# A change to a kernel

A Trainium2 kernel in raw Bass. Each change is traced through the code before it is run; then its result is given, and at the end why.

## The inputs

From the reference program:

~~~python
D_MODEL = 2048
BATCH = 1
SEQ = 512
DEPTH = 1
DEC_BATCH = 8
DEC_SEQ = 1
PAST_LEN = 4096
PAGE_SIZE = 128
MIX_WIDTH = D_MODEL
W_LRU = MIX_WIDTH // 2
LRU_HEADS = 8
LRU_HD = W_LRU // LRU_HEADS
CONV_W = 4
LRU_C = 8.0
W_POOL = MIX_WIDTH - W_LRU
POOL_WINDOWS = (2, 4, 8, 16)
POOL_GROUPS = len(POOL_WINDOWS)
POOL_GD = W_POOL // POOL_GROUPS
POOL_BUF = max(POOL_WINDOWS) - 1
D_FF = 4 * D_MODEL
EPS = 1e-6
kernel_name = "hymba_rglru_pool_decode_step"
_drawn_inputs = setup_inputs
def setup_inputs(seed: int = 0) -> dict:
    key = jax.random.key(seed)
    ks = jax.random.split(key, 24)
    f32 = jnp.float32
    nrm = lambda k, s, sc: jax.random.normal(k, s, f32) * sc
    a0 = jax.random.uniform(ks[10], (DEPTH, W_LRU), f32, 0.9, 0.999)
    base = a0 ** (1.0 / LRU_C)
    lru_lambda = jnp.log(base) - jnp.log1p(-base)
    return {
        "x_prompt": nrm(ks[0], (BATCH, SEQ, D_MODEL), 1.0),
        "x_sample": nrm(ks[1], (DEC_BATCH, DEC_SEQ, D_MODEL), 1.0),
        "state_lru_h": nrm(ks[2], (DEPTH, DEC_BATCH, W_LRU), 0.5),
        "state_conv": nrm(ks[3], (DEPTH, DEC_BATCH, CONV_W - 1, W_LRU), 1.0),
        "state_pool": nrm(ks[4], (DEPTH, DEC_BATCH, POOL_BUF, W_POOL), 1.0),
        "norm_mix_g": 1.0 + nrm(ks[5], (DEPTH, D_MODEL), 0.02),
        "w_in": nrm(ks[6], (DEPTH, D_MODEL, 2 * W_LRU + W_POOL), D_MODEL ** -0.5),
        "conv_w": nrm(ks[7], (DEPTH, CONV_W, W_LRU), CONV_W ** -0.5),
        "conv_b": nrm(ks[8], (DEPTH, W_LRU), 0.01),
        "w_rg_a": nrm(ks[9], (DEPTH, LRU_HEADS, LRU_HD, LRU_HD), LRU_HD ** -0.5),
        "b_rg_a": nrm(ks[11], (DEPTH, W_LRU), 0.01),
        "w_rg_x": nrm(ks[12], (DEPTH, LRU_HEADS, LRU_HD, LRU_HD), LRU_HD ** -0.5),
        "b_rg_x": nrm(ks[13], (DEPTH, W_LRU), 0.01),
        "lru_lambda": lru_lambda,
        "w_pool": nrm(ks[14], (DEPTH, POOL_GROUPS, POOL_GD, POOL_GD), POOL_GD ** -0.5),
        "pool_scale": 0.5 + nrm(ks[15], (DEPTH, W_POOL), 0.05),
        "w_out": nrm(ks[16], (DEPTH, MIX_WIDTH, D_MODEL), MIX_WIDTH ** -0.5),
        "norm_mlp_g": 1.0 + nrm(ks[17], (DEPTH, D_MODEL), 0.02),
        "w_up": nrm(ks[18], (DEPTH, D_MODEL, D_FF), D_MODEL ** -0.5),
        "w_down": nrm(ks[19], (DEPTH, D_FF, D_MODEL), D_FF ** -0.5),
        "norm_final_g": 1.0 + nrm(ks[20], (D_MODEL,), 0.02),
    }
def setup_inputs(seed=0):
    import zlib
    import numpy as np
    out = dict(_drawn_inputs(seed))
    spreads = {}
    factors = {'b_rg_a': 23.486, 'b_rg_x': 8.0, 'norm_mlp_g': 3.25, 'norm_final_g': 8.248}
    for name, (base, spread) in spreads.items():
        noise = np.random.default_rng([zlib.crc32(name.encode()), seed]).standard_normal(out[name].shape)
        drawn = base * np.exp(spread * noise) if base else spread * noise
        out[name] = __import__('jax').numpy.asarray(drawn.astype(out[name].dtype))
    for name, factor in factors.items():
        out[name] = (out[name] * factor).astype(out[name].dtype)
    return out
~~~

## The kernel

This version passes the check below. Parts that the changes do not touch are left out, as marked.

~~~python
from contextlib import ExitStack
import concourse.bass as bass
from concourse import mybir
F32 = mybir.dt.float32
F32R = mybir.dt.float32r
ALU = mybir.AluOpType
ACT = mybir.ActivationFunctionType
AX_X = mybir.AxisListType.X
P = 128
D = 2048
KC = D // P
PROMPT = 512
SAMPLES = 8
TOK = PROMPT + SAMPLES
HALF = TOK // 2
W_LRU = 1024
HEADS = W_LRU // P
CONV_W = 4
WINDOWS = (2, 4, 8, 16)
POOL_BUF = 15
GROUPS = 4
EPS = 1e-6
UNIT = 2 * 256
RING = 4
PAIR_UNITS = 8
IN_PAIRS, OUT_PAIRS = 12, 8
HALF_COLS = PROMPT // 2
FF = 8192
KP = KC // 2
UP_PAIRS = FF // 256
DOWN_KP = FF // 256
PRODUCTS, FORMS = 7, 7
SLOTS, D_RING, WINDOW = 3, 3, 8
A11, S3, A12, A22, S1, S2, S4 = range(FORMS)
PRODUCT_FORM = (A11, S1, A12, S3, S4, S2, A22)
BANK_A, BANK_C, BANK_B, BANK_D = range(4)
PRODUCT_BANK = (BANK_A, BANK_B, BANK_A, BANK_C, BANK_B, BANK_D, BANK_C)
PRODUCT_OPENS = (True, True, False, True, False, True, False)
SEGMENTS = [(n, 0, n) for n in range(1, OUT_PAIRS)]
SEGMENTS += [(0, 0, KP // 2), (0, KP // 2, KP)]
SEGMENTS += [(n, 8 * g + n, min(8 * g + n + 8, DOWN_KP)) for g in range(4) for n in range(OUT_PAIRS) if g + n]
D_UNITS = [(seg, kp) for seg, (_, first, end) in enumerate(SEGMENTS) for kp in range(first, end)]
FIRST_USE, LAST_USE = {}, {}
for _u, (_seg, _kp) in enumerate(D_UNITS):
    FIRST_USE.setdefault(_kp, _u)
    LAST_USE[_kp] = _u
SEG_END = {_seg: _u for _u, (_seg, _) in enumerate(D_UNITS)}
FIRST_SEG = {_n: min(_s for _s, _x in enumerate(SEGMENTS) if _x[0] == _n) for _n in range(OUT_PAIRS)}
X2_SEG = len(SEGMENTS) - 3 * OUT_PAIRS
LAST_SEG = len(SEGMENTS) - OUT_PAIRS
def down_buf(seg):
    return seg % 2
def turn_at(kp):
    return max(FIRST_USE[kp] - 4, D_RING - 1 + kp)
H_HIGH_AT, H_LOW_AT, WORK_AT, Y_HIGH_AT, Y_LOW_AT = (n * KC * TOK * 4 for n in range(5))
W_AT = 5 * KC * TOK * 4
AUX_AT = W_AT + 3 * RING * UNIT * 4
LAST_AT = AUX_AT + 3 * UNIT * 4
ARENA = LAST_AT + (1 + SAMPLES + 3 + SAMPLES + POOL_BUF + SAMPLES) * HEADS * 4
FORM_SET = FORMS * HALF * 4
PAIR_BYTES = 2 * TOK * 4
STAGE_AT = 6 * 2 * FORM_SET
FREE_Y = 2 * FORM_SET
SQRT_2_OVER_PI = 0.7978845608028654
GELU_CUBIC = 0.044715
EXT = 3 + TOK + CONV_W * SAMPLES + 1
EXT_S = 3 + TOK
CONV = EXT_S + CONV_W * (SAMPLES - 1) + 1
PEXT = POOL_BUF + TOK + (POOL_BUF + 1) * SAMPLES
PEXT_S = POOL_BUF + TOK
ROWS_OF = {}
_at = 0
for _name, _n in (("g_mix", KC), ("g_mlp", KC), ("g_final", KC), ("conv_w", CONV_W * HEADS), ("conv_b", HEADS),
                  ("b_a", HEADS), ("b_x", HEADS), ("lam", HEADS), ("pool_scale", HEADS)):
    ROWS_OF[_name] = _at
    _at += _n
VECTORS = _at
ST_LRU, ST_CONV = 0, SAMPLES * HEADS
ST_POOL = ST_CONV + SAMPLES * 3 * HEADS
ST_COLS = ST_POOL + SAMPLES * POOL_BUF * HEADS
class Order:
    def __init__(self, eng, sem):
        self.eng, self.sem, self.count, self.shift = eng, sem, 0, 0
    def mark(self, ins):
        ins.then_inc(self.sem, 1)
        self.count += 1
    def settle(self):
        self.eng.wait_ge(self.sem, self.shift + self.count)
    def enter(self, turn, per_turn):
        self.saved, self.base, self.per_turn = self.shift, self.count, per_turn
        self.shift = self.shift + turn * per_turn
    def leave(self, turns):
        assert self.count - self.base == self.per_turn, (self.count - self.base, self.per_turn)
        self.shift, self.count = self.saved, self.base + turns * self.per_turn
def build(nc, x_prompt, x_sample, state_lru_h, state_conv, state_pool, norm_mix_g, w_in, conv_w, conv_b,
# ... lines 96 to 98 left out
    with ExitStack() as ctx:
        def sb(name, shape, dt=F32):
            return ctx.enter_context(nc.sbuf_tensor(name, shape, dt))
        def sem(name):
            return ctx.enter_context(nc.semaphore(name))
        sb("arena", [P, ARENA // 4])
        arena_at = nc.sbuf_base - ARENA
        def at_byte(name, offset, shape, dt=F32):
            return nc.alloc_sbuf_tensor_at(name, shape, dt, offset=arena_at + offset)
        h_high = at_byte("h_high", H_HIGH_AT, [P, KC, TOK], F32R)
        h_low = at_byte("h_low", H_LOW_AT, [P, KC, TOK], F32R)
# ... lines 110 to 120 left out
        pool_last = at_byte("pool_last", LAST_AT + (4 + 2 * SAMPLES) * HEADS * 4, [P, POOL_BUF + SAMPLES, HEADS])
        x2 = [at_byte(f"x2_{b}", STAGE_AT + b * PAIR_BYTES, [P, 2, TOK]) for b in range(2)]
        blocks = at_byte("blocks", STAGE_AT + 2 * PAIR_BYTES, [P, 4, HALF])
        sums = at_byte("sums", AUX_AT + 2 * UNIT * 4, [P, 3, HALF])
        sets = [at_byte(f"forms{o}", o * 2 * FORM_SET, [P, 2, FORMS, HALF], F32R) for o in range(6)]
        late_high, late_low = (at_byte(f"forms67_{part}", at, [P, 2, FORMS, HALF], F32R)
                               for part, at in (("high", Y_HIGH_AT), ("low", Y_LOW_AT)))
        s_high = [v[:, 0] for v in sets] + [late_high[:, n] for n in range(2)]
        s_low = [v[:, 1] for v in sets] + [late_low[:, n] for n in range(2)]
        even_rows = [at_byte(f"even_rows{b}", at, [P, KP, 256])
                     for b, at in enumerate((Y_HIGH_AT + FREE_Y, W_AT))]
        odd_rows = [at_byte(f"odd_rows{b}", at + KP * 256 * 4, [P, KP, 256])
                    for b, at in enumerate((Y_HIGH_AT + FREE_Y, W_AT))]
        t_sum = at_byte("t_sum", AUX_AT, [P, KP, P])
        slot_at = (Y_LOW_AT + FREE_Y, Y_LOW_AT + FREE_Y + 2 * KP * P * 4, W_AT + 2 * KP * 256 * 4)
        u_high = [at_byte(f"u_high{b}", at, [P, KP, P], F32R) for b, at in enumerate(slot_at)]
        u_low = [at_byte(f"u_low{b}", at + KP * P * 4, [P, KP, P], F32R) for b, at in enumerate(slot_at)]
        parts = at_byte("product_parts", STAGE_AT + 2 * PAIR_BYTES, [P, 4, HALF])
        p1_copy, p5_copy, p57, u2 = (parts[:, n] for n in range(4))
        f_out = [at_byte(f"f_out{b}", STAGE_AT + b * PAIR_BYTES, [P, 4, HALF]) for b in range(2)]
        d_raw = at_byte("d_raw", Y_HIGH_AT + FREE_Y, [P, D_RING, UNIT])
        d_high = at_byte("d_high", Y_HIGH_AT + FREE_Y + D_RING * UNIT * 4, [P, D_RING, 2, 256], F32R)
        d_low = at_byte("d_low", Y_HIGH_AT + FREE_Y + 2 * D_RING * UNIT * 4, [P, D_RING, 2, 256], F32R)
        window_at = [W_AT] + [b * 2 * PAIR_BYTES for b in range(WINDOW - 1)]
        f_high = [at_byte(f"f_high{b}", at, [P, 2, TOK], F32R) for b, at in enumerate(window_at)]
        f_low = [at_byte(f"f_low{b}", at + PAIR_BYTES, [P, 2, TOK], F32R) for b, at in enumerate(window_at)]
        x2_back = [at_byte(f"x2_back{b}", STAGE_AT + b * PAIR_BYTES, [P, 2, TOK]) for b in range(2)]
        resid = at_byte("resid", Y_LOW_AT, [P, KC, TOK])
        rstd = sb("rstd", [P, TOK])
        scratch = sb("scratch", [P, 4, TOK])
        ident = sb("ident", [P, P])
        ones = sb("ones", [P, P])
        vec = sb("vec", [P, P])
        half_bias = sb("half_bias", [P, 2 * HEADS])
        lru_c = sb("lru_c", [P, 2, HEADS])
        tiny = sb("tiny", [P, 4, HEADS])
        xs_t = sb("xs_t", [P, P])
        xs_rows = sb("xs_rows", [P, P])
        inv_count = sb("inv_count", [P, POOL_BUF])
        sumsq = sb("sumsq", [P, 5])
        sq_parts = sb("sq_parts", [P, 4, 4])
        sel = sb("sel", [P, SAMPLES])
        r_final = sb("r_final", [P, 4, 5])
        ps = ctx.enter_context(nc.psum_tensor("ps", [P, 8, 512], F32))
        flat = area[:].rearrange("p k t -> p (k t)")
        x_rows = flat[:, 0:4 * D].rearrange("p (t d) -> p t d", t=4)
        STATE_CHUNKS = 3 + SAMPLES
        state_rows = flat[:, 0:STATE_CHUNKS * P].rearrange("p (n f) -> p n f", n=STATE_CHUNKS)
        at = [0]
        def work(cols):
            at[0] += 2 * cols
            return flat[:, at[0] - 2 * cols:at[0]].rearrange("p (h t) -> p h t", h=2)
        conv_in = work(EXT)
        q = flat[:, 0:2 * TOK].rearrange("p (h t) -> p h t", h=2)
# ... lines 175 to 181 left out
        pooled, head_fix = work(TOK), work(POOL_BUF)
        y_rows = resid[:, :, 0:PROMPT]
        sample_squares = aux_raw[:].rearrange("p (a t) -> p a t", a=4)
        samples_y, samples_out = xs_rows, xs_t
        x_t_dram = nc.dram_tensor("x_t_spill", (KC, P, PROMPT), F32).ap()
        x2_dram = nc.dram_tensor("x2_spill", (OUT_PAIRS, P, 2, TOK), F32).ap()
        f_dram = nc.dram_tensor("f_spill", (DOWN_KP, P, 2, TOK), F32).ap()
# ... lines 189 to 210 left out
        lru_y, y_hi, y_lo = sem("lru_y"), sem("y_hi"), sem("y_lo")
        pooled_ready, pooled_hi, pooled_lo, pool_mm = (sem("pooled_ready"), sem("pooled_hi"), sem("pooled_lo"),
                                                       sem("pool_mm"))
        last_ready, last_t, last_copied = sem("last_ready"), sem("last_t"), sem("last_copied")
        x_back = [sem(f"x_back{b}") for b in range(2)]
        x2_out = [sem(f"x2_out{b}") for b in range(2)]
        pair_evac = sem("pair_evac")
        blocks_ready, sums_ready, out_sq, sq_summed = sem("blocks_ready"), sem("sums_ready"), sem("out_sq"), sem("sq_summed")
        s_hi, s_lo = sem("s_hi"), sem("s_lo")
        rows_in = [[sem(f"{which}_rows_in{b}") for b in range(2)] for which in ("even", "odd")]
        t_ready = {r: sem(f"t_ready{r}") for r in (1, 3, 5, 6)}
        u_hi, u_lo, u_used = sem("u_hi"), sem("u_lo"), sem("u_used")
        p1_copied, p5_copied, p57_ready, u2_ready = sem("p1_copied"), sem("p5_copied"), sem("p57_ready"), sem("u2_ready")
        c11_ready, c_ready, f_relu, f_ready = sem("c11_ready"), sem("c_ready"), sem("f_relu"), sem("f_ready")
        f_out_sent = [sem(f"f_out_sent{b}") for b in range(2)]
        r2_ready = sem("r2_ready")
        d_in = [sem(f"d_in{b}") for b in range(D_RING)]
        d_hi, d_lo, d_used = sem("d_hi"), sem("d_lo"), sem("d_used")
        f_landed = [sem(f"f_landed{b}") for b in range(2)]
        f_hi, f_lo, d_evac = sem("f_hi"), sem("f_lo"), sem("d_evac")
        x2_landed = [sem(f"x2_landed{b}") for b in range(2)]
        f_scaled, x2_added = sem("f_scaled"), sem("x2_added")
        final_sq, final_scaled, final_total = sem("final_sq"), sem("final_scaled"), sem("final_total")
        final_rstd, y_t, y_even, y_odd = sem("final_rstd"), sem("y_t"), sem("y_even"), sem("y_odd")
        y_stored, last_added, samples_sq, samples_ready = (sem("y_stored"), sem("last_added"), sem("samples_sq"),
                                                           sem("samples_ready"))
        states_stored = sem("states_stored")
        def bank(buf, tile):
            return ps[:, 4 * buf + 2 * tile:4 * buf + 2 * tile + 2, 0:HALF]
        def up_block(m, r):
            b = m % 2
            return (even_rows[b][:, :, 0:P], t_sum[:], odd_rows[b][:, :, 0:P], even_rows[b][:, :, P:256],
                    odd_rows[b][:, :, P:256], t_sum[:], odd_rows[b][:, :, 0:P])[r]
        def halves(v):
            return v.rearrange("p (a t) -> p a t", a=2)
        def column(name, c, step=None):
            return vec[:, bass.ds(ROWS_OF[name] + c, 1)]
        w_in_v = w_in[0].rearrange("(k p) e -> p k e", p=P)
        w_out_v = w_out[0].rearrange("(k p) e -> p k e", p=P)
        w_up_v = w_up[0].rearrange("(u i p) e -> p i u e", p=P, i=2)
        w_down_v = w_down[0].rearrange("(k p) e -> p k e", p=P)
        def pool_group(n):
            return len(WINDOWS) - 1 - n
        def y_row(slot):
            return slot if slot < HEADS else HEADS + 2 * pool_group((slot - HEADS) // 2) + slot % 2
        block = ctx.enter_context(nc.Block())
        @block.sync
        def _(sp):
            def load_x(b):
                sp.dma_start(x_rows[:, :, b * 512:(b + 1) * 512],
                             x_prompt[0, :, b * 512:(b + 1) * 512].rearrange("(t p) d -> p t d", p=P)).then_inc(x_in[b], 16)
# ... lines 262 to 272 left out
            def load(n, j, src, first=False):
                if not first:
                    sp.wait_ge(hi_ready, 8 * n + (j - 3))
                    sp.wait_ge(lo_ready, 8 * n + (j - 3))
                    sp.sem_inc(loads, 1)
                sp.dma_start(raw[:, j % RING, :].rearrange("p (k e) -> p k e", k=2), src).then_inc(raw_in[j % RING], 16)
            def load_heads(i):
                sp.dma_start(aux_raw[:, 0:256].rearrange("p (h e) -> p h e", h=2),
                             w_rg_a[0, bass.ds(2 * i, 2)].rearrange("h p e -> p h e")).then_inc(aux_in, 16)
                sp.dma_start(aux_raw[:, 256:512].rearrange("p (h e) -> p h e", h=2),
                             w_rg_x[0, bass.ds(2 * i, 2)].rearrange("h p e -> p h e")).then_inc(aux_in, 16)
            def load_x_unit(i, j, first=False):
                load(2 * i, j, w_in_v[:, 2 * j:2 * j + 2, bass.ds(256 * i, 256)], first)
            def heads_turn(i, first):
                for j in range(RING + 2 if first else 0, PAIR_UNITS):
                    load_x_unit(i, j)
                if first:
                    sp.wait_ge(small_t, 1)
                else:
                    sp.wait_ge(aux_hi, i)
                    sp.wait_ge(aux_lo, i)
                    sp.sem_inc(loads, 1)
                load_heads(i)
                for j in range(PAIR_UNITS):
                    load(2 * i + 1, j, w_in_v[:, 2 * j:2 * j + 2, bass.ds(W_LRU + 256 * i, 256)])
# ... lines 298 to 318 left out
            with sp.Fori(0, OUT_PAIRS) as o:
                for j in range(PAIR_UNITS):
                    load(IN_PAIRS + o, j, w_out_v[:, y_row(2 * j):y_row(2 * j) + 2, bass.ds(256 * o, 256)])
            for m in range(UP_PAIRS):
                b = m % 2
                for i, rows in enumerate((even_rows, odd_rows)):
# ... lines 325 to 331 left out
                    sp.dma_start(rows[b][:], w_up_v[:, i, :, 256 * m:256 * m + 256]).then_inc(rows_in[i][b], 16)
            for u, (seg, kp) in enumerate(D_UNITS):
                n = SEGMENTS[seg][0]
                if u < D_RING:
                    sp.wait_ge(u_lo, PRODUCTS * (UP_PAIRS - 1))
                else:
                    sp.wait_ge(d_lo, u - D_RING + 1)
                sp.dma_start(d_raw[:, u % D_RING, :].rearrange("p (k e) -> p k e", k=2),
                             w_down_v[:, 2 * kp:2 * kp + 2, 256 * n:256 * n + 256]).then_inc(d_in[u % D_RING], 16)
            for m in range(16):
                c, t = m // 4, m % 4
# ... lines 343 to 348 left out
        def _(pool):
# ... lines 350 to 372 left out
            def load_x2(o):
                pool.dma_start(x2[o % 2][:, :, 0:PROMPT],
                               x_t_dram[2 * o:2 * o + 2].rearrange("k p t -> p k t")).then_inc(x_back[o % 2], 16)
# ... lines 376 to 389 left out
            for o in range(OUT_PAIRS):
                pool.wait_ge(pair_evac, 5 + o)
                pool.dma_start(x2_dram[o], x2[o % 2][:]).then_inc(x2_out[o % 2], 16)
                if o < OUT_PAIRS - 2:
                    pool.wait_ge(blocks_ready, 2 * o + 2)
                    pool.wait_ge(out_sq, o + 1)
                    pool.wait_ge(x2_out[o % 2], 16 * (o // 2 + 1))
                    load_x2(o + 2)
            def load_f(kp):
                pool.wait_ge(f_out_sent[kp % 2], 16 * (kp // 2 + 1))
                pool.dma_start(f_in[kp % 2], f_dram[kp]).then_inc(f_landed[kp % 2], 16)
            for m in range(UP_PAIRS):
                pool.wait_ge(f_ready, m + 1)
                pool.dma_start(f_dram[m], f_out[m % 2][:].rearrange("p (k a) t -> p k (a t)", k=2)).then_inc(f_out_sent[m % 2], 16)
                if m == 8:
                    pool.wait_ge(r2_ready, 1)
                    load_f(0)
                    load_f(1)
            for kp in range(2, DOWN_KP):
                pool.wait_ge(f_hi, kp - 1)
                pool.wait_ge(f_lo, kp - 1)
                load_f(kp)
                n = kp - 2 * KP
                if 0 <= n < OUT_PAIRS:
                    if n < 2:
                        pool.wait_ge(x2_out[n], 16 * (OUT_PAIRS // 2))
                        pool.wait_ge(f_out_sent[n], 16 * (UP_PAIRS // 2))
                    else:
                        pool.wait_ge(x2_added, n - 1)
                    pool.dma_start(x2_back[n % 2][:], x2_dram[n]).then_inc(x2_landed[n % 2], 16)
            pool.wait_ge(states_stored, 16 * (6 + 2 * SAMPLES))
        @block.tensor
        def _(pe):
            def unit(n, j, buf, high, low):
                pe.wait_ge(hi_ready, 8 * n + (j + 1))
                pe.wait_ge(lo_ready, 8 * n + (j + 1))
                s = j % RING
                for kk in range(2):
                    k = 2 * j + kk
                    first, last = k == 0, k == KC - 1
                    for t in range(2):
                        wh, wl = (w[:, s, kk, t * P:(t + 1) * P] for w in (w_high, w_low))
                        for a in range(2):
                            out = ps[:, 4 * buf + 2 * t + a, 0:HALF]
                            pe.matmul(out, wh, high[:, k, a * HALF:(a + 1) * HALF], start=first, stop=False)
                        for a in range(2):
                            out = ps[:, 4 * buf + 2 * t + a, 0:HALF]
                            pe.matmul(out, wh, low[:, k, a * HALF:(a + 1) * HALF], start=False, stop=False)
                        for a in range(2):
                            out = ps[:, 4 * buf + 2 * t + a, 0:HALF]
                            mm = pe.matmul(out, wl, high[:, k, a * HALF:(a + 1) * HALF], start=False, stop=last)
                mm.then_inc(unit_used, 1)
            def split_product(banks, w_col, terms, done):
                for a in range(2):
                    out = ps[:, banks + a, 0:HALF]
                    for m, (slot, col) in enumerate(terms):
                        wh, wl = aux_high[:, col:col + P], aux_low[:, col:col + P]
                        xh = y_high[:, bass.ds(slot, 1), a * HALF:(a + 1) * HALF]
                        xl = y_low[:, bass.ds(slot, 1), a * HALF:(a + 1) * HALF]
                        pe.matmul(out, wh, xh, start=(m == 0), stop=False)
                        pe.matmul(out, wh, xl, start=False, stop=False)
                        mm = pe.matmul(out, wl, xh, start=False, stop=(m == len(terms) - 1))
                if done is not None:
                    mm.then_inc(done, 1)
            def gates(i, h):
                if h == 0:
                    pe.wait_ge(xc_hi, i + 1)
                    pe.wait_ge(xc_lo, i + 1)
                    pe.wait_ge(aux_hi, i + 1)
                    pe.wait_ge(aux_lo, i + 1)
                else:
                    pe.wait_ge(gates_tanh, 4 * i + 2)
                split_product(0, h * P, [(2 * i + h, h * P)], None)
                split_product(2, (2 + h) * P, [(2 * i + h, (2 + h) * P)], gates_mm)
            def pool_product(n):
                pe.wait_ge(pooled_hi, n + 1)
                pe.wait_ge(pooled_lo, n + 1)
                pe.wait_ge(aux_hi, 5 + n)
                pe.wait_ge(aux_lo, 5 + n)
                slots = (HEADS + 2 * n, HEADS + 2 * n + 1)
                for t in range(2):
                    split_product(4 * (n % 2) + 2 * t, None, [(slots[k], k * 256 + t * P) for k in range(2)],
                                  pool_mm if t == 1 else None)
            def turn_x(k):
                if k % 4 == 0:
                    pe.wait_ge(x_in[k // 4], 16)
                if k >= 3:
                    pe.wait_ge(x_staged, k - 2)
                for t in range(4):
                    mm = pe.transpose(ps[:, 4 + k % 3, t * P:(t + 1) * P], x_rows[:, t, k * P:(k + 1) * P], ident[:])
                mm.then_inc(x_t, 1)
# ... lines 481 to 513 left out
            def gate_pair(i, first):
                if first:
                    pe.wait_ge(states_copied, 2)
                    pe.wait_ge(mean_ready, 1)
                else:
                    pe.wait_ge(gate_evac, 2 * i)
                for j in range(PAIR_UNITS):
                    unit(2 * i + 1, j, 1, h_high, h_low)
                    if j == 5:
                        gates(i, 0)
                    if j == 6:
                        gates(i, 1)
# ... lines 526 to 542 left out
            def out_unit(o, j, buf):
                unit(IN_PAIRS + o, j, buf, y_high, y_low)
# ... lines 545 to 567 left out
            def product(m, r):
# ... lines 569 to 582 left out
                if r == 6:
                    pe.wait_ge(p57_ready, m + 1)
                for k in range(KP):
                    if m == 0 and r == 0:
                        pe.wait_ge(s_hi, 2 * k + 2)
# ... lines 588 to 591 left out
                    pe.matmul(out, wh, xl, start=False, stop=False, skip_group_check=True)
                    mm = pe.matmul(out, wl, xh, start=False, stop=(k == KP - 1), skip_group_check=True)
                mm.then_inc(u_used, 1)
            for m in range(UP_PAIRS):
                if m == 1:
                    pe.wait_ge(mean_ready, 2)
                for r in range(PRODUCTS):
                    product(m, r)
                    if m == 0 and r == 2:
# ... lines 601 to 606 left out
                        mm.then_inc(total_ready, 1)
            for u, (seg, kp) in enumerate(D_UNITS):
                n, seg_first, seg_end = SEGMENTS[seg]
                if kp == seg_first:
                    if seg < 2:
                        pe.wait_ge(c_ready, UP_PAIRS - 1 + seg)
                        pe.wait_ge(c11_ready, UP_PAIRS - 1 + seg)
                    else:
                        pe.wait_ge(d_evac, seg - 1)
                pe.wait_ge(d_hi, u + 1)
                pe.wait_ge(d_lo, u + 1)
                pe.wait_ge(f_hi, kp + 1)
                pe.wait_ge(f_lo, kp + 1)
                fh, fl = f_high[kp % WINDOW], f_low[kp % WINDOW]
                for kk in range(2):
                    opens = kp == seg_first and kk == 0
                    closes = kp == seg_end - 1 and kk == 1
                    for t in range(2):
                        wh, wl = (w[:, u % D_RING, kk, t * P:(t + 1) * P] for w in (d_high, d_low))
                        outs = [ps[:, 4 * down_buf(seg) + 2 * t + a, 0:HALF] for a in range(2)]
                        for a in range(2):
                            pe.matmul(outs[a], wh, fh[:, kk, a * HALF:(a + 1) * HALF], start=opens, stop=False)
# ... lines 629 to 633 left out
            def totals(col, tiles):
                for t in range(4):
                    for a in range(2):
                        mm = pe.matmul(ps[:, 0, col + t:col + t + 1], scratch[:, tiles + a, t * P:(t + 1) * P], ones[:, 0:1],
                                       start=(a == 0), stop=(a == 1))
                return mm
            def turn_back(m):
                c, t = m // 4, m % 4
                if t == 0:
                    pe.wait_ge(final_scaled, 2 * c + (3 if c == 3 else 2))
                if m >= 7:
                    pe.wait_ge(y_even if (m - 7) % 2 == 0 else y_odd, (m - 7) // 2 + 1)
                for f in range(4):
                    mm = pe.transpose(ps[:, 1 + m % 7, f * P:(f + 1) * P], resid[:, 4 * c + f, t * P:(t + 1) * P],
                                      ident[:])
                mm.then_inc(y_t, 1)
            pe.wait_ge(d_evac, len(SEGMENTS) - 1)
            pe.wait_ge(final_sq, OUT_PAIRS - 1)
            totals(0, 2)
# ... lines 653 to 657 left out
            pe.matmul(ps[:, 0, 8:9], sample_squares[:, 0, :], ones[:, 0:1], start=True, stop=True).then_inc(final_total, 1)
            pe.wait_ge(d_evac, len(SEGMENTS))
            for m in range(3, 16):
                turn_back(m)
# ... lines 662 to 665 left out
        def _(act):
            order = Order(act, act_order)
            def convert(n, j, first=False):
                act.wait_ge(raw_in[j % RING], 32 * n + 16 * (j // RING + 1))
                if not first:
                    act.wait_ge(unit_used, 8 * n + (j - 3))
                act.activation(w_high[:, j % RING].rearrange("p k e -> p (k e)"), raw[:, j % RING, :],
                               ACT.Copy).then_inc(hi_ready, 1)
            def convert_aux(m, landed, user, used):
                act.wait_ge(aux_in, landed)
                if user is not None:
                    act.wait_ge(user, used)
                act.activation(aux_high[:], aux_raw[:], ACT.Copy).then_inc(aux_hi, 1)
            def root(m):
                act.wait_ge(mean_ready, m)
                act.activation(scratch[:, 1, :], scratch[:, 0, :], ACT.Sqrt).then_inc(root_ready, 1)
            def squares(j):
                b = j // 2
                act.wait_ge(x_in[b], 16)
                for t in (2 * (j % 2), 2 * (j % 2) + 1):
                    act.wait_ge(sumsq_ready, 4 * b + t + 1)
                    act.activation(ps[:, 7, :], x_rows[:, t, b * 512:(b + 1) * 512], ACT.Square,
                                   accum_out=sq_parts[:, t, b:b + 1]).then_inc(sumsq_ready, 1)
# ... lines 689 to 703 left out
            def gate_activations(i, h):
                act.wait_ge(gates_mm, 2 * i + (h + 1))
                act.activation(halves(tanh_a[:, h]), bank(0, 0), ACT.Tanh, scale=0.5,
                               bias=half_bias[:, bass.ds(2 * i + h, 1)]).then_inc(gates_tanh, 1)
                act.activation(halves(tanh_x[:, h]), bank(0, 1), ACT.Tanh, scale=0.5,
                               bias=half_bias[:, bass.ds(2 * i + h + HEADS, 1)]).then_inc(gates_tanh, 1)
                act.wait_ge(gates_tanh, 4 * i + (2 * h + 1))
                act.activation(q[:, h], tanh_a[:, h], ACT.Exp, scale=lru_c[:, 1, bass.ds(2 * i + h, 1)],
                               bias=lru_c[:, 1, bass.ds(2 * i + h, 1)]).then_inc(decay_exp, 1)
                act.activation(tanh_a[:, h], tanh_a[:, h], ACT.Tanh, scale=lru_c[:, 0, bass.ds(2 * i + h, 1)],
                               bias=lru_c[:, 0, bass.ds(2 * i + h, 1)]).then_inc(decay_tanh, 1)
# ... lines 715 to 765 left out
            def pool_result(n):
                act.wait_ge(pool_mm, n + 1)
                for t in range(2):
                    act.activation(halves(y_high[:, HEADS + 2 * n + t, :]), bank(n % 2, t), ACT.Copy,
                                   scale=column("pool_scale", 2 * pool_group(n) + t)).then_inc(y_hi, 1)
            def pool_slot(n, j):
                if j == 2 and n >= 2:
                    pool_result(n - 2)
                if j == 2 and n >= 1:
                    convert_aux(3 + n, 128 + 16 * n, pool_mm if n >= 2 else gates_mm, n - 1 if n >= 2 else 8)
                if j == 6 and n >= 1:
                    act.wait_ge(pooled_ready, n)
                    act.activation(y_high[:, HEADS + 2 * n - 2:HEADS + 2 * n, :], pooled, ACT.Copy).then_inc(pooled_hi, 1)
# ... lines 779 to 784 left out
            def x2_blocks(o):
                act.wait_ge(pair_evac, o + 5)
                act.wait_ge(s_lo, 2 * o)
                for t in range(2):
                    act.activation(blocks[:, 2 * t:2 * t + 2, :], halves(x2[o % 2][:, t, :]), ACT.Copy,
                                   scale=column("g_mlp", 2 * o + t)).then_inc(blocks_ready, 1)
            def x2_squares(o):
                if o == 0:
                    act.wait_ge(spilled[2], 64)
                    act.wait_ge(spilled[3], 64)
                else:
                    act.wait_ge(sq_summed, o)
                act.activation(scratch[:, 2:4, :] if o == 0 else scratch[:, 0:2, :], x2[o % 2][:], ACT.Square).then_inc(out_sq, 1)
            def forms_high(o):
                act.wait_ge(sums_ready, o + 1)
                if o == 6:
                    act.wait_ge(unit_used, 154)
                if o == 7:
                    act.wait_ge(unit_used, 160)
                act.activation(s_high[o][:, 0:4, :], blocks[:], ACT.Copy).then_inc(s_hi, 1)
                act.activation(s_high[o][:, 4:FORMS, :], sums[:], ACT.Copy).then_inc(s_hi, 1)
# ... lines 806 to 831 left out
            def f_free(m):
                if m >= 2:
                    act.wait_ge(f_out_sent[m % 2], 16 * (m // 2))
                else:
                    act.wait_ge(x2_out[m], 16 * (OUT_PAIRS // 2))
                    act.wait_ge(out_sq, OUT_PAIRS - 1 + m)
                    act.wait_ge(blocks_ready, 2 * (OUT_PAIRS - 1 + m))
# ... lines 839 to 859 left out
            def f_squares(m):
                act.wait_ge(c_ready, m + 1)
                act.activation(f_out[m % 2][:, 1:4, :], f_out[m % 2][:, 1:4, :], ACT.Relu).then_inc(f_relu, 1)
                act.wait_ge(c11_ready, m + 1)
                act.wait_ge(f_relu, m + 1)
                act.activation(f_out[m % 2][:], f_out[m % 2][:], ACT.Square).then_inc(f_ready, 1)
# ... lines 866 to 873 left out
            def down_high(u):
                act.wait_ge(d_in[u % D_RING], 16 * (u // D_RING + 1))
                if u >= D_RING:
                    act.wait_ge(d_used, u - D_RING + 1)
                act.activation(d_high[:, u % D_RING].rearrange("p k e -> p (k e)"), d_raw[:, u % D_RING, :],
                               ACT.Copy).then_inc(d_hi, 1)
            def window_high(kp):
                act.wait_ge(f_scaled, kp + 1)
                if kp >= WINDOW:
                    act.wait_ge(d_used, LAST_USE[kp - WINDOW] + 1)
                elif kp >= 1:
                    act.wait_ge(u_used, PRODUCTS * UP_PAIRS)
                else:
                    act.wait_ge(u_lo, PRODUCTS * UP_PAIRS)
                act.activation(f_high[kp % WINDOW][:], f_in[kp % 2], ACT.Copy).then_inc(f_hi, 1)
            def final_steps(p):
                act.wait_ge(d_evac, LAST_SEG + p + 1)
                if p == 0:
                    act.wait_ge(f_lo, DOWN_KP)
                    act.activation(scratch[:, 2:4, :], resid[:, 0:2, :], ACT.Square).then_inc(out_sq, 1)
                    act.wait_ge(out_sq, OUT_PAIRS + 1)
                else:
                    act.wait_ge(final_sq, p)
                    act.activation(scratch[:, 0:2, :], resid[:, 2 * p:2 * p + 2, :], ACT.Square).then_inc(out_sq, 1)
                    act.wait_ge(out_sq, OUT_PAIRS + 1 + p)
                for t in range(2):
# ... lines 900 to 902 left out
            def final_last():
                k = KC - 2
                act.wait_ge(last_added, 1)
                act.wait_ge(final_sq, OUT_PAIRS - 1)
                act.activation(scratch[:, 0, :], resid[:, k, :], ACT.Square).then_inc(out_sq, 1)
                act.wait_ge(d_evac, len(SEGMENTS))
                act.activation(scratch[:, 1, :], resid[:, k + 1, :], ACT.Square).then_inc(out_sq, 1)
                act.wait_ge(samples_sq, 2)
                act.wait_ge(out_sq, 2 * OUT_PAIRS + 1)
                for t in range(2):
                    act.activation(resid[:, k + t, :], resid[:, k + t, :], ACT.Copy,
                                   scale=column("g_final", k + t)).then_inc(final_scaled, 1)
# ... lines 915 to 943 left out
        def _(dve):
# ... lines 945 to 947 left out
            def convert(n, j, first=False):
                dve.wait_ge(hi_ready, 8 * n + (j + 1))
                if not first:
                    dve.wait_ge(unit_used, 8 * n + (j - 3))
                s = j % RING
                dve.tensor_tensor(w_low[:, s].rearrange("p k e -> p (k e)"), raw[:, s, :],
                                  w_high[:, s].rearrange("p k e -> p (k e)").bitcast(F32),
                                  ALU.subtract).then_inc(lo_ready, 1)
            def convert_aux(m):
                dve.wait_ge(aux_hi, m + 1)
                dve.tensor_tensor(aux_low[:], aux_raw[:], aux_high[:].bitcast(F32), ALU.subtract).then_inc(aux_lo, 1)
            def newton(y, v, t, root):
                step(dve.reciprocal(y, root))
                settle()
                step(dve.tensor_tensor(t, y, y, ALU.mult))
                settle()
                step(dve.tensor_tensor(t, t, v, ALU.mult))
                settle()
                step(dve.tensor_scalar(t, t, -0.5, 1.5, ALU.mult, ALU.add))
                settle()
                return dve.tensor_tensor(y, y, t, ALU.mult)
# ... lines 969 to 971 left out
            def stage_x(k):
                dve.wait_ge(x_t, k + 1)
                if k >= 4:
                    dve.wait_ge(spilled[k % 4], 16 * (k // 4))
                    dve.wait_ge(x_hi, k - 3)
                    dve.wait_ge(x_lo, k - 3)
                dve.tensor_copy(scratch[:, k % 4, 0:PROMPT], ps[:, 4 + k % 3, :]).then_inc(x_staged, 1)
# ... lines 979 to 1043 left out
            TAIL_STEPS = 14
# ... lines 1045 to 1088 left out
            GATE_STEPS = 5 + 4 + 3 + 1
            def softplus(part):
# ... lines 1091 to 1118 left out
                if part == 3:
# ... lines 1120 to 1122 left out
                    step(dve.scalar_tensor_tensor(out=s, in0=p, scalar=1.0, in1=s, op0=ALU.add, op1=ALU.mult))
                    step(dve.tensor_scalar(e, lam, -1.0, 0.0, ALU.mult, ALU.max))
                    settle()
                    step(dve.scalar_tensor_tensor(out=e, in0=s, scalar=2.0, in1=e, op0=ALU.mult, op1=ALU.add))
# ... lines 1127 to 1132 left out
            dve.scalar_tensor_tensor(out=tiny[:, 0, :], in0=lam, scalar=-1.0, in1=lam, op0=ALU.mult,
                                     op1=ALU.max).then_inc(lam_ready, 1)
            for j in range(PAIR_UNITS):
                convert(0, j, j < RING)
# ... lines 1137 to 1191 left out
            def pool_result(n):
                for t in range(2):
                    dve.wait_ge(y_hi, 4 + 2 * n + t + 1)
                    y = HEADS + 2 * n + t
                    ins = dve.scalar_tensor_tensor(out=halves(y_low[:, y, :]), in0=bank(n % 2, t),
                                                   scalar=column("pool_scale", 2 * pool_group(n) + t),
                                                   in1=halves(y_high[:, y, :]).bitcast(F32), op0=ALU.mult, op1=ALU.subtract)
                    ins.then_inc(y_lo, 1)
                dve.wait_ge(y_lo, 4 + 2 * n + 2)
                dve.memset(sel[:, 0:1], 0.0).then_inc(pair_evac, 1)
# ... lines 1202 to 1255 left out
            def pool_slot(n, j):
                if j == 2 and n >= 2:
                    pool_result(n - 2)
                if j == 2 and n >= 1:
                    convert_aux(3 + n)
                if n >= 1:
                    pool_steps(n - 1, j)
# ... lines 1263 to 1268 left out
            def x2_add(o):
                x = x2[o % 2]
                dve.wait_ge(x_back[o % 2], 16 * (o // 2 + 1))
                step(dve.tensor_copy(x[:, :, PROMPT:TOK],
                                     xs_t[:].rearrange("p (b c) -> p c b", b=SAMPLES)[:, 2 * o:2 * o + 2, :]))
                settle()
                dve.wait_ge(unit_used, 8 * o + 104)
                v = x[:].rearrange("p k (a t) -> p k a t", a=2)
                dve.tensor_tensor(v, ps[:, 4 * (o % 2):4 * (o % 2) + 4, 0:HALF].rearrange("p (k a) t -> p k a t", a=2), v,
                                  ALU.add).then_inc(pair_evac, 1)
# ... lines 1279 to 1291 left out
            def forms_low(o):
                dve.wait_ge(sums_ready, o + 1)
                dve.wait_ge(s_hi, 2 * o + 1)
                dve.tensor_tensor(s_low[o][:, 0:4, :], blocks[:], s_high[o][:, 0:4, :].bitcast(F32), ALU.subtract).then_inc(s_lo, 1)
                dve.wait_ge(s_hi, 2 * o + 2)
                dve.tensor_tensor(s_low[o][:, 4:FORMS, :], sums[:], s_high[o][:, 4:FORMS, :].bitcast(F32),
                                  ALU.subtract).then_inc(s_lo, 1)
            def squares_add(o):
                dve.wait_ge(out_sq, o + 1)
                if o == 0:
                    dve.memset(sel[:, 0:1], 0.0).then_inc(sq_summed, 1)
                else:
                    dve.wait_ge(sq_summed, o)
                    dve.tensor_tensor(scratch[:, 2:4, :], scratch[:, 2:4, :], scratch[:, 0:2, :], ALU.add).then_inc(sq_summed, 1)
# ... lines 1306 to 1356 left out
            def weights_low(q):
                m, r = divmod(q, PRODUCTS)
                dve.wait_ge(u_hi, q + 1)
                if r in t_ready:
                    dve.wait_ge(t_ready[r], m + 1)
                dve.tensor_tensor(u_low[q % SLOTS][:], up_block(m, r), u_high[q % SLOTS][:].bitcast(F32),
                                  ALU.subtract).then_inc(u_lo, 1)
            def up_sums(q):
# ... lines 1365 to 1377 left out
                if r == 2:
# ... lines 1379 to 1381 left out
                    if c >= 2:
                        dve.wait_ge(f_out_sent[c % 2], 16 * (c // 2))
                    else:
                        dve.wait_ge(x2_out[c], 16 * (OUT_PAIRS // 2))
# ... lines 1386 to 1391 left out
            def mlp_norm():
                dve.wait_ge(total_ready, 2)
                dve.tensor_scalar(halves(scratch[:, 0, :]), ps[:, 4:6, 0:HALF], 1.0 / D, EPS, ALU.mult,
                                  ALU.add).then_inc(mean_ready, 1)
                dve.wait_ge(mean_ready, 2)
                step(dve.reciprocal(rstd[:], scratch[:, 0, :]))
                settle()
                step(dve.tensor_tensor(scratch[:, 1, :], rstd[:], scratch[:, 0, :], ALU.mult))
                settle()
                step(dve.tensor_scalar(scratch[:, 1, :], scratch[:, 1, :], -1.0, 2.0, ALU.mult, ALU.add))
                settle()
                dve.tensor_tensor(rstd[:], rstd[:], scratch[:, 1, :], ALU.mult).then_inc(r2_ready, 1)
# ... lines 1404 to 1410 left out
            squares_add(OUT_PAIRS - 1)
            for turn in range(2, PRODUCTS * UP_PAIRS):
                m, r = divmod(turn, PRODUCTS)
                if r == 0:
# ... lines 1415 to 1426 left out
            def window_scale(kp):
                dve.wait_ge(f_landed[kp % 2], 16 * (kp // 2 + 1))
                dve.wait_ge(r2_ready, 1)
                dve.tensor_tensor(f_in[kp % 2], f_in[kp % 2], rstd[:].unsqueeze(1).broadcast_to([P, 2, TOK]),
                                  ALU.mult).then_inc(f_scaled, 1)
            def window_low(kp):
                dve.wait_ge(f_hi, kp + 1)
                dve.wait_ge(f_scaled, kp + 1)
                dve.tensor_tensor(f_low[kp % WINDOW][:], f_in[kp % 2], f_high[kp % WINDOW][:].bitcast(F32),
                                  ALU.subtract).then_inc(f_lo, 1)
            def down_low(u):
                s = u % D_RING
                dve.wait_ge(d_hi, u + 1)
                if u >= D_RING:
                    dve.wait_ge(d_used, u - D_RING + 1)
                dve.tensor_tensor(d_low[:, s].rearrange("p k e -> p (k e)"), d_raw[:, s, :],
                                  d_high[:, s].rearrange("p k e -> p (k e)").bitcast(F32), ALU.subtract).then_inc(d_lo, 1)
            def down_add(seg):
                n, b = SEGMENTS[seg][0], 4 * down_buf(seg)
                r = resid[:, 2 * n:2 * n + 2, :].rearrange("p k (a t) -> p k a t", a=2)
                v = ps[:, b:b + 4, 0:HALF].rearrange("p (k a) t -> p k a t", a=2)
                dve.wait_ge(d_used, SEG_END[seg] + 1)
                if seg == FIRST_SEG[n]:
                    dve.tensor_copy(r, v).then_inc(d_evac, 1)
                else:
                    dve.wait_ge(d_evac, seg)
                    dve.tensor_tensor(r, v, r, ALU.add).then_inc(d_evac, 1)
                if X2_SEG <= seg < X2_SEG + OUT_PAIRS:
                    dve.wait_ge(d_evac, seg + 1)
                    dve.wait_ge(x2_landed[n % 2], 16 * (n // 2 + 1))
                    r = resid[:, 2 * n:2 * n + 2, :]
                    dve.tensor_tensor(r, r, x2_back[n % 2][:], ALU.add).then_inc(x2_added, 1)
            def final(p):
                if p == 0:
                    dve.wait_ge(out_sq, OUT_PAIRS + 1)
                    dve.memset(sel[:, 0:1], 0.0).then_inc(final_sq, 1)
                else:
                    dve.wait_ge(out_sq, OUT_PAIRS + 1 + p)
                    dve.wait_ge(final_sq, p)
                    dve.tensor_tensor(scratch[:, 2:4, :], scratch[:, 2:4, :], scratch[:, 0:2, :], ALU.add).then_inc(final_sq, 1)
            for u in range(len(D_UNITS)):
                if u == D_RING:
                    window_scale(0)
                    window_low(0)
                    up_sums(PRODUCTS * UP_PAIRS + 1)
                    window_scale(1)
                    up_sums(PRODUCTS * UP_PAIRS + 2)
                for kp in range(1, DOWN_KP):
                    if turn_at(kp) == u:
                        window_low(kp)
                    if turn_at(kp) == u + 1 and kp >= 2:
                        window_scale(kp)
                down_low(u)
                for seg in range(len(SEGMENTS) - 1):
                    if SEG_END[seg] + D_RING == u:
                        down_add(seg)
                        if seg > LAST_SEG:
                            final(seg - LAST_SEG - 1)
            for seg in range(LAST_SEG, len(SEGMENTS) - 1):
                if SEG_END[seg] + D_RING >= len(D_UNITS):
                    down_add(seg)
                    final(seg - LAST_SEG - 1)
            final(OUT_PAIRS - 2)
            dve.wait_ge(final_sq, OUT_PAIRS - 1)
# ... lines 1491 to 1494 left out
            dve.wait_ge(d_used, len(D_UNITS))
            for t, done in enumerate((last_added, d_evac)):
                dve.tensor_tensor(halves(resid[:, KC - 2 + t, :]), bank(1, t), halves(resid[:, KC - 2 + t, :]),
                                  ALU.add).then_inc(done, 1)
            dve.wait_ge(last_added, 1)
            dve.wait_ge(d_evac, len(SEGMENTS))
            tail = resid[:, KC - 2:KC, PROMPT:TOK].unsqueeze(3).broadcast_to([P, 2, SAMPLES, KC])
            dve.tensor_tensor(sample_squares[:, 1:3, :].rearrange("p a (b c) -> p a b c", b=SAMPLES), tail, tail,
                              ALU.mult).then_inc(samples_sq, 1)
# ... lines 1504 to 1522 left out
_INS = ["x_prompt", "x_sample", "state_lru_h", "state_conv", "state_pool", "norm_mix_g", "w_in", "conv_w", "conv_b",
        "w_rg_a", "b_rg_a", "w_rg_x", "b_rg_x", "lru_lambda", "w_pool", "pool_scale", "w_out", "norm_mlp_g", "w_up",
        "w_down", "norm_final_g"]
_OUTS = [(1, 512, 2048), (8, 1, 2048), (1, 1, 1024), (1, 1, 3, 1024), (1, 1, 15, 1024), (1, 8, 1024), (1, 8, 3, 1024),
         (1, 8, 15, 1024)]
def kernel(**inputs):
# ... lines 1529 to 1534 left out
    for name in _INS:
        a = _np.ascontiguousarray(inputs[name])
        arrays[f"in_{name}_dram"] = a
        args.append(nc.dram_tensor(f"in_{name}_dram", a.shape, _mybir.dt.from_np(a.dtype), kind="ExternalInput").ap())
    for i, shape in enumerate(_OUTS):
        args.append(nc.dram_tensor(f"out_{i}_dram", shape, _mybir.dt.float32, kind="ExternalOutput").ap())
    build(nc, *args)
    r = _run(nc, [arrays], core_ids=[0])
    return tuple(r.results[0][f"out_{i}_dram"] for i in range(len(_OUTS)))
~~~

## The check

Each version is built for the chip and then run in the instruction-level simulator with its race detector on. The run must end, and the outputs must be finite and agree with the reference within bounds. A version can fail by a data race, a semaphore race, a deadlock, NaN or inf, wrong values, a read of memory that it has not written, or a refusal by the build. The simulator fills memory that was never written with NaN and refuses most reads of bytes that still belong to an earlier tile.

## Change 1, to the kernel above

~~~diff
--- before.py
+++ after.py
@@ -38,7 +38,8 @@
 PRODUCT_OPENS = (True, True, False, True, False, True, False)
 SEGMENTS = [(n, 0, n) for n in range(1, OUT_PAIRS)]
 SEGMENTS += [(0, 0, KP // 2), (0, KP // 2, KP)]
-SEGMENTS += [(n, 8 * g + n, min(8 * g + n + 8, DOWN_KP)) for g in range(4) for n in range(OUT_PAIRS) if g + n]
+SEGMENTS += [(n, 8 * g + n, min(8 * g + n + 8, 3 * KP)) for g in range(3) for n in range(OUT_PAIRS) if g + n]
+SEGMENTS += [(n, 3 * KP, DOWN_KP) for n in range(OUT_PAIRS)]
 D_UNITS = [(seg, kp) for seg, (_, first, end) in enumerate(SEGMENTS) for kp in range(first, end)]
 FIRST_USE, LAST_USE = {}, {}
 for _u, (_seg, _kp) in enumerate(D_UNITS):
@@ -51,7 +52,9 @@
 def down_buf(seg):
     return seg % 2
 def turn_at(kp):
-    return max(FIRST_USE[kp] - 4, D_RING - 1 + kp)
+    if kp < 3 * KP:
+        return max(FIRST_USE[kp] - 4, D_RING - 1 + kp)
+    return LAST_USE[kp - WINDOW] + 4
 H_HIGH_AT, H_LOW_AT, WORK_AT, Y_HIGH_AT, Y_LOW_AT = (n * KC * TOK * 4 for n in range(5))
 W_AT = 5 * KC * TOK * 4
 AUX_AT = W_AT + 3 * RING * UNIT * 4
@@ -144,7 +147,6 @@
         window_at = [W_AT] + [b * 2 * PAIR_BYTES for b in range(WINDOW - 1)]
         f_high = [at_byte(f"f_high{b}", at, [P, 2, TOK], F32R) for b, at in enumerate(window_at)]
         f_low = [at_byte(f"f_low{b}", at + PAIR_BYTES, [P, 2, TOK], F32R) for b, at in enumerate(window_at)]
-        x2_back = [at_byte(f"x2_back{b}", STAGE_AT + b * PAIR_BYTES, [P, 2, TOK]) for b in range(2)]
         resid = at_byte("resid", Y_LOW_AT, [P, KC, TOK])
         rstd = sb("rstd", [P, TOK])
         scratch = sb("scratch", [P, 4, TOK])
@@ -229,7 +231,7 @@
         f_landed = [sem(f"f_landed{b}") for b in range(2)]
         f_hi, f_lo, d_evac = sem("f_hi"), sem("f_lo"), sem("d_evac")
         x2_landed = [sem(f"x2_landed{b}") for b in range(2)]
-        f_scaled, x2_added = sem("f_scaled"), sem("x2_added")
+        f_scaled = sem("f_scaled")
         final_sq, final_scaled, final_total = sem("final_sq"), sem("final_scaled"), sem("final_total")
         final_rstd, y_t, y_even, y_odd = sem("final_rstd"), sem("y_t"), sem("y_even"), sem("y_odd")
         y_stored, last_added, samples_sq, samples_ready = (sem("y_stored"), sem("last_added"), sem("samples_sq"),
@@ -409,14 +411,12 @@
                 pool.wait_ge(f_hi, kp - 1)
                 pool.wait_ge(f_lo, kp - 1)
                 load_f(kp)
-                n = kp - 2 * KP
+                n = kp - 2 * KP + 1
                 if 0 <= n < OUT_PAIRS:
                     if n < 2:
                         pool.wait_ge(x2_out[n], 16 * (OUT_PAIRS // 2))
-                        pool.wait_ge(f_out_sent[n], 16 * (UP_PAIRS // 2))
-                    else:
-                        pool.wait_ge(x2_added, n - 1)
-                    pool.dma_start(x2_back[n % 2][:], x2_dram[n]).then_inc(x2_landed[n % 2], 16)
+                    pool.wait_ge(d_evac, X2_SEG + n + 1)
+                    pool.dma_start(resid[:, 2 * n:2 * n + 2, :], x2_dram[n], accum_op=ALU.add).then_inc(x2_landed[n % 2], 16)
             pool.wait_ge(states_stored, 16 * (6 + 2 * SAMPLES))
         @block.tensor
         def _(pe):
@@ -1450,12 +1450,9 @@
                     dve.tensor_copy(r, v).then_inc(d_evac, 1)
                 else:
                     dve.wait_ge(d_evac, seg)
+                    if X2_SEG + OUT_PAIRS <= seg < LAST_SEG:
+                        dve.wait_ge(x2_landed[n % 2], 16 * (n // 2 + 1))
                     dve.tensor_tensor(r, v, r, ALU.add).then_inc(d_evac, 1)
-                if X2_SEG <= seg < X2_SEG + OUT_PAIRS:
-                    dve.wait_ge(d_evac, seg + 1)
-                    dve.wait_ge(x2_landed[n % 2], 16 * (n // 2 + 1))
-                    r = resid[:, 2 * n:2 * n + 2, :]
-                    dve.tensor_tensor(r, r, x2_back[n % 2][:], ALU.add).then_inc(x2_added, 1)
             def final(p):
                 if p == 0:
                     dve.wait_ge(out_sq, OUT_PAIRS + 1)
~~~

### Trace

1. The hunks, in order.
- `SEGMENTS`: the rows for `g` = 0..2 are capped at `3 * KP`, and eight segments `(n, 3 * KP, DOWN_KP)` are appended. This touches unit numbers, `FIRST_USE`, `LAST_USE` and `SEG_END`.
- `turn_at`: for `kp >= 24` it returns `LAST_USE[kp - WINDOW] + 4`. This sets when DVE emits `window_low` and `window_scale`.
- `x2_back` is removed: two SBUF views at `STAGE_AT`.
- `x2_added` is removed: one semaphore.
- Pool's loop: `n = kp - 2 * KP + 1`. The `f_out_sent` and `x2_added` waits go, `pool.wait_ge(d_evac, X2_SEG + n + 1)` comes in, and the DMA becomes an accumulate from `x2_dram[n]` into `resid`, incrementing `x2_landed[n % 2]`.
- `down_add`: a wait on `x2_landed` for segments `X2_SEG + OUT_PAIRS <= seg < LAST_SEG`; the old add of `x2_back` goes.

2. Segment table, with `KP` = 8, `DOWN_KP` = 32, `OUT_PAIRS` = 8.
- Segments 0..6 are `(n, 0, n)`, lengths 1..7, units 0..27.
- Segments 7 and 8 are `(0,0,4)` and `(0,4,8)`, units 28..31 and 32..35.
- Segments 9..15 are `(n, n, n+8)`, n = 1..7, units 36..91.
- Segments 16..23 are `(n, 8+n, 16+n)`, units 92..155.
- Segments 24..31 are `(n, 16+n, 24)`, lengths 8..1, units 156..191.
- Segments 32..39 are `(n, 24, 32)`, units 192..255.

There are 40 segments and 256 units. `X2_SEG` = 40 - 24 = 16 and `LAST_SEG` = 32. Column n = 5 gets [0,5), [5,13), [13,21), [21,24), [24,32): every `kp` once. No segment is empty, the shortest being `(7,23,24)`. Coverage closes.

3. Window reuse in the tail. Is a slot overwritten while still needed? `kp` 16..23 have last uses 156, 164, 171, 177, 182, 186, 189, 191. So `turn_at(24..31)` = 160, 168, 175, 181, 186, 190, 193, 195, while first uses are 192..199. The low parts are therefore emitted before the units that read them. `window_high` waits `act.wait_ge(d_used, LAST_USE[kp - WINDOW] + 1)`, and `window_low` follows `f_hi`, so each overwrite follows the last read. `d_used` reaching 157 while DVE is at unit 160 needs only `down_low(156)`, already emitted. This closes on those waits.

4. At the seam, `turn_at(23)` = max(163 - 4, 25) = 159 and `turn_at(24)` = 160. In the iteration u = 159, `window_low(23)` comes first and `window_scale(24)` next, since the loop goes up in `kp`. The two use different `f_in` buffers. This closes.

5. Accumulate DMA legality. It is issued from `pool`, the SWDGE queue, where the Trainium skill places accumulating DMAs; both sides are fp32, and the destination is SBUF. The shapes agree: `resid[:, 2n:2n+2, :]` and `x2_dram[n]` are both [P, 2, TOK]. The Trainium skill warns that another access to the same bytes must be kept apart from an accumulating DMA. Before it, `d_evac >= 16 + n + 1` shows that `down_add(16 + n)` has written the column. After it, segment 24 + n, the next to touch that column, waits `x2_landed[n % 2]` at 16 * (n // 2 + 1). For n = 3 that is 32 on `x2_landed[1]`: loads 1 and 3. Can loads n and n + 2 share increments before a wait for n? Load 2 is issued when `d_evac` is 19, and segment 24 waits for 16 on the same semaphore. Whether load 0's increments must have landed by then has no printed line, so a partial-count mix is a possible secondary weakness. Reaching it depends on whether Pool gets that far.

6. Pool's program order under the new index. `n = kp - 15`, so n = 0 falls at `kp` = 15 and n = 7 at `kp` = 22. The loop body for `kp` = 15 is: wait `f_hi >= 14`, wait `f_lo >= 14`, `load_f(15)`, wait `x2_out[0]` at 64, wait `d_evac >= 17`, then the accumulate. Only afterwards does `kp` = 16 begin and issue `load_f(16)`. Before the change, n = 0 came at `kp` = 16, after `load_f(16)`, and had no wait on `d_evac`.

7. Who raises `d_evac` to 17? `down_add(seg)` increments it once per segment, so the seventeenth comes from `down_add(16)`. It is emitted on DVE where `SEG_END[seg] + D_RING == u`. `SEG_END[16]` = 99 and `D_RING` = 3, so u = 102. The only other printed increment of `d_evac` is the final add, after the whole unit loop.

8. Does DVE need `f_landed` for `kp` = 16 before that? `kp` = 16 is first used by segment 17, `(1, 9, 17)`, units 100..107, at unit 107. `turn_at(16)` = max(107 - 4, 18) = 103. The scale is emitted under `if turn_at(kp) == u + 1 and kp >= 2`, thus at u = 102: the same iteration as `down_add(16)`. Within an iteration the body runs the `kp` loop, then `down_low(u)`, then the `seg` loop. So `window_scale(16)` stands ahead of `down_add(16)` in DVE's stream.

9. `window_scale(16)` begins with `dve.wait_ge(f_landed[kp % 2], 16 * (kp // 2 + 1))`, that is `f_landed[0] >= 144`. The even loads 0, 2, ..., 14 give eight increments of 16, or 128. The ninth is `load_f(16)`, which Pool has not reached. Pool waits for `d_evac >= 17`, which comes from `down_add(16)`, behind DVE's wait. DVE and Pool wait on each other.

10. Could something else break the cycle? `load_f` is called only by Pool: for 0 and 1 in the up loop, and in this loop. DVE executes its waits in stream order, so it cannot pass `window_scale(16)` to reach `down_add(16)`. `d_evac` stands at 16 then: `down_add(15)` was emitted at 91 + 3 = 94. PE can start segment 17, whose wait is `d_evac >= 16`, but it stops for missing `d_lo` or `f_hi` and raises neither semaphore. No timing changes this.

11. Earlier points. For `kp` = 14, n = -1 adds no wait. `load_f(15)` precedes the new wait, so `window_scale(15)` at u = 94 is served and `window_low(15)` at u = 95 goes through. The run therefore gets to unit 102. The removed `f_out_sent` waits guarded `x2_back`, which is gone, and no accumulate DMA has been issued by then. The left-out lines (such as `final_steps`, `up_sums` and `product`) do not sit in this part of the Pool or DVE stream.

12. Weighing. The new segment order and window turns hold. The partial-count question on `x2_landed` lies beyond the stop. The fault met first is the cycle at unit 102: Pool's `d_evac >= 17` ahead of `load_f(16)`, against DVE's `f_landed[0] >= 144` ahead of `down_add(16)`. It holds on every schedule. The forecast is a deadlock.

Verdict before the run: it deadlocks (chance of passing: 3 in 100).

### Result

The version deadlocked.

~~~text
DeadlockException: Deadlock detected!
simulate(): machine quiescent with 5 timeline(s) still parked — deadlock:
  Core 0: DVE waits for PL, PL waits for DVE.
  The program has branches, so an instruction said to be still to come may never run.
  Core 0: DVE is stuck at I-23892 (EventSemaphore, just before kernel.py:1430): f_landed0 (Sem208) is 128 and must be >= 144. PL I-1483 (DMACopy, kernel.py:402) would add 16, but comes 2 instructions after I-1479, where PL is stuck; 7 more instructions would add to it.
  Core 0: PL is stuck at I-1479 (DMACopy, kernel.py:419): d_evac (Sem212) is 16 and must be >= 17. DVE I-23899 (TensorTensor, kernel.py:1455) would add 1, but comes 5 instructions after I-23892, where DVE is stuck; 23 more instructions would add to it.
  Core 0: SP is stuck at I-900 (DMACopy, kernel.py:341): d_lo (Sem206) is 102 and must be >= 103. DVE I-23896 (TensorTensor, kernel.py:1442) would add 1, but comes 3 instructions after I-23892, where DVE is stuck; 153 more instructions would add to it.
  Core 0: ACT is stuck at I-20111 (EventSemaphore, just before kernel.py:888): f_scaled (Sem215) is 16 and must be >= 17. DVE I-23893 (TensorTensor, kernel.py:1430) would add 1, but comes 1 instruction after I-23892, where DVE is stuck; 15 more instructions would add to it.
  Core 0: PE is stuck at I-13429 (EventSemaphore, just before kernel.py:628): d_lo (Sem206) is 102 and must be >= 103. DVE I-23896 (TensorTensor, kernel.py:1442) would add 1, but comes 3 instructions after I-23892, where DVE is stuck; 153 more instructions would add to it.
~~~

## Trying a fix

Step 9 found it: DVE's `f_landed0` 128 against 144 lacks `load_f(16)`, which follows Pool's `d_evac` 16 against 17. `n = kp - 2 * KP + 1` must lose its `+ 1`. Step 5's shared `x2_landed` counts also get an order, supplied by waiting for load n - 2.

~~~diff
--- before.py
+++ after.py
@@ -412,8 +412,10 @@
                 pool.wait_ge(f_lo, kp - 1)
                 load_f(kp)
-                n = kp - 2 * KP + 1
+                n = kp - 2 * KP
                 if 0 <= n < OUT_PAIRS:
                     if n < 2:
                         pool.wait_ge(x2_out[n], 16 * (OUT_PAIRS // 2))
+                    else:
+                        pool.wait_ge(x2_landed[n % 2], 16 * (n // 2))
                     pool.wait_ge(d_evac, X2_SEG + n + 1)
                     pool.dma_start(resid[:, 2 * n:2 * n + 2, :], x2_dram[n], accum_op=ALU.add).then_inc(x2_landed[n % 2], 16)
~~~

Now `load_f(16 + n)` precedes the wait for `down_add(16 + n)`, emitted at unit 102 + 8n. The next scale comes at 110 + 8n for n below 7, and at 159 against 158 for n = 7, so no cycle remains. The added wait orders each `x2_landed` increment after those counted earlier and depends only on an issued DMA. Left-out ACT order in the tail and the accumulating DMA remain risks; a pass is likely. Chance of passing: 86 in 100.

The patched version passed the check.

The run confirms that the index change cures the deadlock; the patched version was not run on a chip. The added wait orders loads n and n + 2, as `x2_added` once did. The patch gives up issuing each accumulate one load earlier; accumulate-in-place stays. The `+ 1` did not strictly have to go: running DVE's `seg` loop ahead of its `kp` loop within each unit would also put `down_add(16 + n)` before the scale that needs `load_f(16 + n)`. That order was not run.

## Why change 1 failed

The rule is the code's own: a queue runs its waits in program order, so a wait on another queue's progress is safe only if that progress needs nothing queued behind it. The starting kernel had no `d_evac` wait in this Pool loop, and its `x2_added` wait trailed by two additions. A chip would hang too: the Trainium skill names an unsatisfiable set of semaphore waits as a usual cause of kernel hangs.

The trace in hindsight. Steps 6 to 9 decided it.

Step 3 is false in "needs only `down_low(156)`": unit 156 opens segment 24, so PE also waits for `d_evac` at 23, plus `d_hi`, `f_hi` and `f_lo`. `down_add(22)`, at 147 + 3 = 150, precedes u = 160, so the conclusion stands.

Step 5's doubt lay beyond the stop. The starting kernel ordered loads n and n + 2 through `x2_added`; the patched version does so with Pool's `x2_landed` wait. The failing run stopped before any accumulate, so it says nothing of this.

To carry over. When a wait on a consumer's progress is put into a queue that also feeds that consumer, find the next load behind the wait and check that the consumer reaches the awaited increment before it needs that load, down to the order inside one loop iteration.
